# Two-layer trunk with four sequence mixers and a Strassen feed-forward block

A Trainium2 kernel in Tile, and a series of changes to it. Each change is traced through the code, then its result is given.

Each of two layers normalises `x`, runs the mixers named `ssd`, `gla`, `ret` and `fox`, merges them through gated up-projections and `w_out`, then runs a SwiGLU feed-forward. The projections split each float32 operand into a high and a low F32R tile, and `mm3` adds three TensorE products in PSUM. Weights arrive as slabs of eight 128-column blocks: DMA into a `wr` tile, then `convert` on ScalarE and VectorE into `wh` and `wl`, with `ahead` keeping one slab beyond the current one. Most feed-forward input products go through `strassen`, whose left operands also use `wh` and `wl`. Tile inserts all semaphores, and slots per tag (33 for `TT` tiles, three each for `wh` and `wl`, four for each PSUM tag) bound what is live.

## The inputs

The reference program's inputs, by name, type and shape:

~~~text
x: float32 [1, 512, 1024]
positions: int32 [1, 512]
ln1: float32 [2, 1024]
ln2: float32 [2, 1024]
w_in: float32 [2, 1024, 8220]
fox_bf: float32 [2, 4]
fox_qn: float32 [2, 64]
fox_kn: float32 [2, 64]
gla_w2: float32 [2, 16, 256]
gla_b: float32 [2, 256]
gla_norm: float32 [2, 64]
ret_norm: float32 [2, 64]
ssd_conv_w: float32 [2, 4, 768]
ssd_conv_b: float32 [2, 768]
ssd_dt_bias: float32 [2, 8]
ssd_a_log: float32 [2, 8]
ssd_d: float32 [2, 8]
ssd_norm: float32 [2, 512]
w_up_a: float32 [2, 256, 1024]
w_up_b: float32 [2, 256, 1024]
w_up_c: float32 [2, 256, 1024]
w_up_d: float32 [2, 512, 1024]
w_out: float32 [2, 1024, 1024]
w_ffn_in: float32 [2, 1024, 5632]
w_ffn_out: float32 [2, 2816, 1024]
~~~

## The kernel

This version passes the check below. Parts that the changes do not touch are left out, as marked.

~~~python
import math
from contextlib import ExitStack
import numpy as np
import concourse.bass as bass
import concourse.tile as tile
from concourse import mybir
from concourse._compat import with_exitstack
F32 = mybir.dt.float32
F32R = mybir.dt.float32r
I32 = mybir.dt.int32
AF = mybir.ActivationFunctionType
ALU = mybir.AluOpType
AX = mybir.AxisListType
PSUM = bass.MemoryType.PSUM
P = 128
S = 512
D = 1024
KD = D // P
NB = S // P
FFN = 2816
NF = FFN // P
DEPTH = 2
NH = 4
EPS = 1e-6
BIG = -3.0e38
C_FQ, C_FK, C_FV, C_FF = 0, 256, 512, 768
C_GQ, C_GK, C_GV, C_GLR, C_GR = 772, 1028, 1284, 1540, 1556
C_RQ, C_RK, C_RV, C_RG = 1812, 2068, 2324, 2580
C_Z, C_X, C_DT, C_G = 2836, 3348, 4116, 4124
SLAB = 8
AHEAD = 2
WARM = 11
TILE = 5.2
LAG = 1
PACE = (4.5, 5.0, 5.0, 7.5)
WIDE = 256 + 28
PARTS = (6, 6, 6, 4)
PLAIN = 2
FRONT = 26 * 8 + 24 + 2 * 16 + 32 * 8 + 80 + 64 + 2 * PLAIN * KD
BLOCKS = FRONT + NF * KD
TOKEN = (10, 11, 12, 25, 26, 41, 42)
SLABS = DEPTH * BLOCKS // SLAB
HK = KD // 2
H = S // 2
QUADS = DEPTH * (NF - PLAIN) // 2 * 4
LOGG = np.log(1.0 - 2.0 ** (-5.0 - np.arange(NH, dtype=np.float64)))
def _const_parts():
    i = np.arange(P)
    same = (i[:, None] // 64) == (i[None, :] // 64)
    up = (i[:, None] <= i[None, :]).astype(np.float64)
    perm = np.zeros((P, P))
    for m in range(P):
# ... lines 53 to 64 left out
    kdec = np.exp((P - 1.0 - i)[:, None] * LOGG[None, :]) * 0.125
    inv = (10000.0 ** (-np.arange(32) / 32.0))[i % 32][:, None]
    sgn = np.repeat(np.array([-1.0] * 4 + [1.0] * 8)[None, :], P, 0)
    one = np.ones((P, 1))
    exact = [
        ("uo", np.concatenate([up, np.ones((P, P))], 1)),
        ("lst", (i[:, None] > i[None, :]).astype(np.float64)),
        ("bones", same.astype(np.float64)),
        ("ubd", up * same),
        ("perm", perm),
        ("sel8", ((i[:, None] % 8 == np.arange(8)[None]) & (i[:, None] < 64)).astype(np.float64)),
        ("sel4", ((i[:, None] % 4 == np.arange(4)[None]) & (i[:, None] % 32 < 16) & (i[:, None] < 64)).astype(np.float64)),
    ]
    return exact, [
        ("ident", np.eye(P)),
# ... lines 80 to 82 left out
        ("inv", inv),
        ("sgn", sgn),
        ("blk8", (i[:, None] // 8 == np.arange(4)[None]).astype(np.float64)),
        ("blk4", (i[:, None] // 4 == np.arange(4)[None]).astype(np.float64)),
        ("eps", one * EPS),
        ("one", one),
        ("hpi", one * (math.pi / 2)),
    ]
def _layout(parts):
    off, at = {}, 0
    for n, w in parts:
        off[n] = (at, w)
        at += w
    return off, at
EXACT_OFF, EXACT_N = _layout([(n, a.shape[1]) for n, a in _const_parts()[0]])
CONST_OFF, CONST_N = _layout([(n, a.shape[1]) for n, a in _const_parts()[1]])
PAR_OFF, PAR_N = _layout([
    ("ln1", 8), ("ln2", 8), ("fqn", 1), ("fkn", 1), ("gn", 1), ("rn", 1), ("sn", 4),
    ("cw", 24), ("cb", 6), ("dsk", 4), ("b12", 12), ("alog", 8), ("w2", 256),
])
def _bits8(v):
    m, e = math.frexp(v)
    return math.ldexp(math.floor(m * 256) / 256, e)
def _two_pi_parts():
    r, out = 2 * math.pi, []
    for _ in range(3):
        c = _bits8(r)
        out.append(c)
        r -= c
    return out + [float(np.float32(r))]
@with_exitstack
def trunk(ctx: ExitStack, tc: tile.TileContext, keys, qkeys, xin, pos, wst, wsq, par, ext, cst, out):
    nc = tc.nc
    V, A, G, T = nc.vector, nc.scalar, nc.gpsimd, nc.tensor
    cp = ctx.enter_context(tc.tile_pool(name="cp", bufs=1))
    gap = [ctx.enter_context(tc.tile_pool(name="gap0", bufs=1))]
    wp = ctx.enter_context(tc.tile_pool(name="wp", bufs=3))
    gap.append(ctx.enter_context(tc.tile_pool(name="gap1", bufs=1)))
    bp = ctx.enter_context(tc.tile_pool(name="bp", bufs=1))
    np_ = ctx.enter_context(tc.tile_pool(name="np", bufs=4))
    sp = ctx.enter_context(tc.tile_pool(name="sp", bufs=3))
    pm = ctx.enter_context(tc.tile_pool(name="pm", bufs=4, space=PSUM))
    px = ctx.enter_context(tc.tile_pool(name="px", bufs=4, space=PSUM))
    uid = [0]
    def nm(s):
        uid[0] += 1
        return f"{s}{uid[0]}"
    def pad(pool, n):
        pool.tile([P, n // 4], F32, tag=nm("pad"), name=nm("pad"))
    def piece(tag, shift=0):
        t = wp.tile([P, SLAB * P + 64], F32R, tag=tag, name=nm(tag))
        return t[:, shift:shift + SLAB * P]
    pools = {}
    def phase(**bufs):
        if not pools:
            for g, n in zip(gap, (64, 256)):
                if n:
                    pad(g, n)
        st = ExitStack()
        pad(st.enter_context(tc.tile_pool(name=nm("gap"), bufs=1)), 128 if "fp" in bufs else 64)
        for n, b in bufs.items():
            pools[n] = st.enter_context(tc.tile_pool(name=nm(n), bufs=b, reuse_waits="tile"))
        return st
    def mixers():
        return phase(gp=2, vp=2, bd=1, tp=33)
    def TT(dtype=F32):
        return pools["tp"].tile([P, S], dtype, tag="t", name=nm("t"))
    def NT(dtype=F32):
        return np_.tile([P, S], dtype, tag="n", name=nm("n"))
    def FT(shape, dtype=F32):
        return pools["fp"].tile(shape, dtype, tag="f", name=nm("f"))
    def MM():
        return pm.tile([P, S], F32, tag="mm", name=nm("mm"))
    def MX():
        return px.tile([P, S], F32, tag="mx", name=nm("mx"))
    def SM(shape, tag, bufs=None):
        return sp.tile(shape, F32, tag=tag, name=nm(tag), bufs=bufs)
    def chunked(ap, n=NB):
        return ap.rearrange("p (c t) -> p c t", c=n)
    def mm(o, l, r, start, stop):
        T.matmul(o, lhsT=l, rhs=r, start=start, stop=stop, skip_group_check=True)
    def mm3(o, l, r, start, stop):
        (lh, ll), (rh, rl) = l, r
        mm(o, lh, rh, start, False)
        mm(o, lh, rl, False, False)
        mm(o, ll, rh, False, stop)
    def mm2(o, l, r, start, stop):
        pairs = [(a, r) for a in l] if isinstance(l, tuple) else [(l, b) for b in r]
        for i, (a, b) in enumerate(pairs):
            mm(o, a, b, start and i == 0, stop and i == 1)
    def split(src, hi, lo):
        A.copy(out=hi, in_=src)
        V.tensor_tensor(out=lo, in0=src, in1=hi.bitcast(F32), op=ALU.subtract)
        return hi, lo
    def split_tile(t):
        return split(t, TT(F32R), TT(F32R))
    def split_small(t, shape, tag):
        return split(t, sp.tile(shape, F32R, tag=tag + "h", name=nm(tag), bufs=1), sp.tile(shape, F32R, tag=tag + "l", name=nm(tag), bufs=1))
    seen = {"set": None, "last": None}
    def order(a, b):
        tc.add_manual_dep(a.ins, b.ins.name, mybir.DependencyInfo(mybir.DependencyClass.NoSync, mybir.DependencyReason.DATA), reason="table")
    def act(out, in_, func, **kw):
        want = {AF.Ln: "natural_log_exp_and_others", AF.Exp: "natural_log_exp_and_others", AF.Silu: "silu_and_others", AF.Sin: "silu_and_others", AF.Sigmoid: "sigmoid_and_others"}.get(func)
        pre = None
        if want and want != seen["set"]:
            pre = A.preload_act_table_set(want)
            if seen["last"] is not None:
                order(pre, seen["last"])
            seen["set"] = want
            seen["pre"] = pre
        i = A.activation(out=out, in_=in_, func=func, **kw)
        if want:
            order(i, seen["pre"])
            seen["last"] = i
        return i
    raw, ready = [], []
    cap = [SLABS]
    def load():
        n = len(raw)
        if n < SLABS:
            t = wp.tile([P, SLAB * P], F32, tag="wr", name=nm("wr"), bufs=2)
            for h in halves(n):
                nc.sync.dma_start(out=t[:, h], in_=wst[n][:, h])
            raw.append(t)
    def halves(n):
        w = SLAB * P
        return [slice(0, w // 2), slice(w // 2, w)] if n < 2 else [slice(0, w)]
    def convert():
        n = len(ready)
        if n < SLABS:
            far = n % (BLOCKS // SLAB) in TOKEN
            hi, lo = (piece("wh", 16), piece("wl", 48)) if far else (piece("wh"), piece("wl"))
            for h in halves(n):
                split(raw[n][:, h], hi[:, h], lo[:, h])
            ready.append((hi, lo))
            raw[n] = None
    def ahead(n):
        while len(ready) < min(SLABS, cap[0], n):
            if len(raw) == len(ready):
                load()
            convert()
    def block(*key, width=1):
        n = len(keys)
        if n % SLAB == 0:
            ahead(n // SLAB + AHEAD)
            if n // SLAB:
                ready[n // SLAB - 1] = None
        for i in range(width):
            keys.append(key[:-1] + (key[-1] + i * P,))
        i = n % SLAB
        hi, lo = ready[n // SLAB]
        sl = slice(i * P, (i + width) * P)
        return hi[:, sl], lo[:, sl]
    def wide(l, k):
        if k % 3 == 0:
            n = len(keys)
            assert n % SLAB == 0
            ahead(n // SLAB + AHEAD)
            keys.extend([("wide", l, k, 0)] * SLAB)
        hi, lo = ready[len(keys) // SLAB - 1]
        assert (len(keys) // SLAB - 1) % (BLOCKS // SLAB) in TOKEN
        sl = slice((k % 3) * WIDE, (k % 3 + 1) * WIDE)
        return hi[:, sl], lo[:, sl]
    scope = mixers()
    x = cp.tile([P, KD, S], F32, name="x")
    pr = cp.tile([P, DEPTH, PAR_N], F32, name="pr")
    nc.sync.dma_start(out=x[:, 0], in_=xin[:, 0])
    nc.scalar.dma_start(out=pr[:, 0], in_=par[:, 0])
    load()
    for a, b in ((1, 2), (2, 4)):
        nc.sync.dma_start(out=x[:, a:b], in_=xin[:, a:b])
    load()
    for a in (4, 6):
        nc.sync.dma_start(out=x[:, a:a + 2], in_=xin[:, a:a + 2])
    load()
    cs = cp.tile([P, CONST_N], F32, name="cs")
    cr = cp.tile([P, EXACT_N], F32R, name="cr")
    posi = []
    def constants():
        for o in range(0, EXACT_N, S):
            w = min(S, EXACT_N - o)
            t = TT()
            nc.scalar.dma_start(out=t[:, :w], in_=ext[:, o:o + w])
            G.tensor_copy(out=cr[:, o:o + w], in_=t[:, :w])
        nc.scalar.dma_start(out=cs, in_=cst)
        posi.append(TT(I32))
        nc.scalar.dma_start(out=posi[0], in_=pos)
        nc.scalar.dma_start(out=pr[:, 1:], in_=par[:, 1:])
    warm = TT()
    G.memset(warm, 0.0)
# ... lines 273 to 275 left out
    def C(n):
        o, w = CONST_OFF[n]
        return cs[:, o:o + w]
    def R(n):
        o, w = EXACT_OFF[n]
        return cr[:, o:o + w]
    ident = C("ident")
    lst, bones, ubd, perm, uo = (R(n) for n in ("lst", "bones", "ubd", "perm", "uo"))
    sel8 = R("sel8").rearrange("p (g r) -> p r g", g=2)
    sel4 = R("sel4")
    U, ones = uo[:, :P], uo[:, P:2 * P]
    Uf = U.bitcast(F32)
    dret = C("dret").rearrange("p (h t) -> p h t", h=NH)
    qdec = C("qdec").rearrange("p (h t) -> p h t", h=2)
    kdec = C("kdec")
    eps, one, hpi = C("eps"), C("one"), C("hpi")
    cosT = cp.tile([P, S], F32, name="cosT")
    sinT = cp.tile([P, S], F32, name="sinT")
    def rotary():
        ang = TT()
        V.tensor_copy(out=ang, in_=posi.pop())
        V.tensor_scalar(out=ang, in0=ang, scalar1=C("inv"), scalar2=None, op0=ALU.mult)
        n = TT()
        V.tensor_scalar(out=n, in0=ang, scalar1=1.0 / (2 * math.pi), scalar2=12582912.0, op0=ALU.mult, op1=ALU.add)
        V.tensor_scalar(out=n, in0=n, scalar1=-12582912.0, scalar2=None, op0=ALU.add)
        for c in _two_pi_parts():
            V.scalar_tensor_tensor(out=ang, in0=n, scalar=-c, in1=ang, op0=ALU.mult, op1=ALU.add)
        V.tensor_scalar(out=ang, in0=ang, scalar1=3.1415925, scalar2=-3.1415925, op0=ALU.min, op1=ALU.max)
        act(out=sinT, in_=ang, func=AF.Sin)
        act(out=n, in_=ang, func=AF.Abs)
        act(out=cosT, in_=n, func=AF.Sin, scale=-1.0, bias=hpi)
    def newton(r, total, width, a=None):
        a = TT() if a is None else a
        V.scalar_tensor_tensor(out=a, in0=total, scalar=width * EPS, in1=r, op0=ALU.add, op1=ALU.mult)
        V.scalar_tensor_tensor(out=a, in0=a, scalar=-0.5 / width, in1=r, op0=ALU.mult, op1=ALU.mult)
        V.scalar_tensor_tensor(out=r, in0=a, scalar=1.5, in1=r, op0=ALU.add, op1=ALU.mult)
    def rstd_of(total, width):
        r = NT()
        act(out=r, in_=total, func=AF.Ln, scale=1.0 / width, bias=eps)
        act(out=r, in_=r, func=AF.Exp, scale=-0.5)
        newton(r, total, width, NT())
        return r
    class Norm:
        def __init__(self, gain, shift=0):
            self.gain = gain
            self.hi, self.lo = (self.room(t, shift) for t in ("xh", "xl"))
            self.part = []
        def room(self, tag, shift):
            t = bp.tile([P, KD * S + P // 2], F32R, tag=tag, name=nm(tag))
            return t[:, shift:shift + KD * S].rearrange("p (k s) -> p k s", k=KD)
        def __getitem__(self, k):
            return self.hi[:, k], self.lo[:, k]
        def feed(self, k, squares=True):
            g = self.gain[:, k:k + 1]
            act(out=self.hi[:, k], in_=x[:, k], func=AF.Copy, scale=g)
            V.scalar_tensor_tensor(out=self.lo[:, k], in0=x[:, k], scalar=g, in1=self.hi[:, k].bitcast(F32), op0=ALU.mult, op1=ALU.subtract)
            if squares:
                self.square(k)
        def square(self, k):
            last = k == KD - 1
            sq = NT()
            act(out=sq, in_=x[:, k], func=AF.Square)
            if k < 2:
                self.part.append(sq)
            else:
                e = G if k % 2 else V
# ... lines 342 to 345 left out
        def rstd(self, tokens=False):
            ps = MM()
            mm2(ps, ones, split(self.sum, NT(F32R), NT(F32R)), True, True)
            if tokens:
                pt = MM()
                for tb in range(NB):
                    mm(pt[:, tb:tb + 1], self.sum[:, tb * P:(tb + 1) * P], one, True, True)
            self.r = rstd_of(ps, D)
            if tokens:
                self.rt = SM([P, NB], "rt", 1)
                act(out=self.rt, in_=pt[:, :NB], func=AF.Ln, scale=1.0 / D, bias=eps)
                act(out=self.rt, in_=self.rt, func=AF.Exp, scale=-0.5)
                newton(self.rt, pt[:, :NB], D, SM([P, NB], "rta", 1))
    def group(name, l, cols, src, nk, hook=None):
        ps = [MX() for _ in cols]
        for k in range(nk):
            if hook and k == 4:
                hook()
            for i, c in enumerate(cols):
                mm3(ps[i], block(name, l, k, c), src[k], k == 0, k == nk - 1)
        return ps
    def proj(name, l, c, src, nk):
        ps = MM()
        for k in range(nk):
            mm3(ps, block(name, l, k, c), src[k], k == 0, k == nk - 1)
        return ps
    def layer(l, n1, scope):
        sbd = pools["bd"].tile([P, 7, 2, P], F32, name=nm("sbd"))
        G.memset(sbd, 0.0)
        gp, vp = pools["gp"], pools["vp"]
        cap[0] = len(keys) // SLAB + FRONT // SLAB
        def PR(n):
            o, w = PAR_OFF[n]
            return pr[:, l, o:o + w]
        fill = []
        owed = [0.0]
        def pull(us):
            owed[0] += us
            while owed[0] > 0 and fill:
                cost, f = fill.pop(0)
                f()
                owed[0] -= cost
        def drain(gen, us):
            for want in gen:
                pull(us * (1 if want is None else want))
        def mix(a, b):
            n = max(len(a), len(b))
            return [t for i in range(n) for l_ in (a, b) for t in l_[i:i + 1]]
        xs = [None] * 6
        sz = [None] * 4
        cw, cb = PR("cw"), PR("cb")
        def conv(i, src):
            c = TT()
            V.tensor_scalar(out=c, in0=src, scalar1=cw[:, 18 + i:19 + i], scalar2=cb[:, i:i + 1], op0=ALU.mult, op1=ALU.add)
            for d in (1, 2, 3):
                kk = 3 - d
                V.scalar_tensor_tensor(out=c[:, d:], in0=src[:, :S - d], scalar=cw[:, kk * 6 + i:kk * 6 + i + 1], in1=c[:, d:], op0=ALU.mult, op1=ALU.add)
            act(out=c, in_=c, func=AF.Silu)
            xs[i] = c
        def scaled(ps, scale=None):
            t = TT()
            if scale is None:
                V.tensor_tensor(out=t, in0=ps, in1=n1.r, op=ALU.mult)
            else:
                V.scalar_tensor_tensor(out=t, in0=ps, scalar=scale, in1=n1.r, op0=ALU.mult, op1=ALU.mult)
            return t
        def first():
            for k in range(KD):
                n1.square(k)
            constants()
# ... lines 416 to 426 left out
        def keep(dst, i, c, scale=None):
            def go():
                dst[i] = scaled(proj("w_in", l, c, n1, KD), scale)
            return TILE, go
        def tokmajor(dst, c, stacked=False):
            st = {}
            def go(half):
                def f():
                    if half == 0:
                        if not stacked:
                            dst.append(vp.tile([P, NB, 256], F32, tag="v", name=nm("v")))
                        st["ps"] = [MM(), MM()]
                    for k in range(4 * half, 4 * half + 4):
                        w = block("w_in", l, k, c, width=2)
                        assert (len(keys) - 1) // SLAB % (BLOCKS // SLAB) in TOKEN
                        for tb in range(NB):
                            ts = slice(tb * P, (tb + 1) * P)
                            o = st["ps"][tb // 2][:, (tb % 2) * 256:(tb % 2) * 256 + 256]
                            mm3(o, (n1.hi[:, k, ts], n1.lo[:, k, ts]), w, k == 0 and tb % 2 == 0, k == KD - 1)
                    if half:
                        for tb in range(NB):
                            v, rt = st["ps"][tb // 2][:, (tb % 2) * 256:(tb % 2) * 256 + 256], n1.rt[:, tb:tb + 1]
                            if stacked:
                                t = TT(F32R).rearrange("p (h s d) -> p h s d", h=NH, s=2)
                                v = v.rearrange("p (h d) -> p h d", h=NH)
                                act(out=t[:, :, 0], in_=v, func=AF.Copy, scale=rt)
                                V.scalar_tensor_tensor(out=t[:, :, 1], in0=v, scalar=rt, in1=t[:, :, 0].bitcast(F32), op0=ALU.mult, op1=ALU.subtract)
                                dst.append(t)
                            else:
                                act(out=dst[0][:, tb], in_=v, func=AF.Copy, scale=rt)
# ... lines 457 to 460 left out
        gv = [vp.tile([P, NB, 256], F32, tag="v", name=nm("v"))]
# ... lines 462 to 498 left out
        glrT = sp.tile([96, S], F32R, tag="glrT", name=nm("glrT"), bufs=1)
        G.memset(glrT.bitcast(F32), 1.0)
        w2 = sp.tile([96, 256], F32R, tag="w2", name=nm("w2"), bufs=1)
        A.copy(out=w2, in_=PR("w2")[:96])
        V.tensor_tensor(out=w2[64:], in0=PR("w2")[64:96], in1=w2[64:].bitcast(F32), op=ALU.subtract)
        ps = MX()
        for tb in range(NB):
# ... lines 506 to 511 left out
        for tb in range(1, NB):
            V.tensor_tensor(out=lfp[:, tb], in0=lfp[:, tb - 1], in1=lf[:, tb - 1], op=ALU.add)
        dts = split_small(dta, [P, NB, 8], "dts")
        def stacked_rows(ps, n, blocks):
            t, r = TT(), TT(F32R)
            if n < 32:
                V.memset(t[:32], 0.0)
            V.tensor_tensor(out=chunked(t[:n]), in0=ps[:n, :P].unsqueeze(1).broadcast_to([n, NB, P]), in1=C(blocks)[:n].unsqueeze(2).broadcast_to([n, NB, P]), op=ALU.mult)
            G.memset(r[64:].bitcast(F32), 0.0)
            A.copy(out=r[:32], in_=t[:32])
            V.tensor_tensor(out=r[32:64], in0=t[:32], in1=r[:32].bitcast(F32), op=ALU.subtract)
            return r
        def headnorm(pos_, gain, gates_, res):
            sq = []
            for po in pos_:
# ... lines 527 to 531 left out
            for q in sq:
                ps = MX()
                mm2(ps, bones, q, True, True)
                pn.append(ps)
            yield
# ... lines 537 to 547 left out
        def ssd():
# ... lines 549 to 566 left out
            for ps in pcb:
                t = TT()
                V.tensor_tensor(out=chunked(t), in0=chunked(ps), in1=Uf.unsqueeze(1).broadcast_to([P, NB, P]), op=ALU.mult)
                cbm.append(t)
            yield
            ps = MX()
# ... lines 573 to 576 left out
            ps = MX()
            mm(ps[:32, :P], dta.rearrange("p c h -> p (c h)"), Uf, True, True)
            rows = stacked_rows(ps, 32, "blk8")
            sel = TT(F32R)
            G.tensor_copy(out=sel.rearrange("p (r g n) -> p r g n", r=4, g=2), in_=sel8.unsqueeze(3).broadcast_to([P, 4, 2, 64]))
            xdt, xdw = [], []
            for c in range(NB):
# ... lines 584 to 586 left out
                t = TT()
                V.tensor_tensor(out=chunked(t, 8), in0=chunked(ps, 8), in1=dt[:, c].unsqueeze(2).broadcast_to([P, 8, 64]), op=ALU.mult)
                xdt.append(t)
                if c < NB - 1:
                    w = TT()
                    G.tensor_tensor(out=chunked(w, 8), in0=chunked(t, 8), in1=wend[:, c].unsqueeze(2).broadcast_to([P, 8, 64]), op=ALU.mult)
                    xdw.append(w)
                if c % 2:
# ... lines 595 to 598 left out
            for c in range(NB - 1):
# ... lines 600 to 606 left out
                else:
                    V.tensor_tensor(out=chunked(t, 4), in0=chunked(prev, 4), in1=dec[:, c].unsqueeze(2).broadcast_to([P, 4, 64]), op=ALU.mult)
                    V.tensor_tensor(out=t, in0=t, in1=ps[:, :256], op=ALU.add)
                prev = t
                hst[c + 1] = t
            ce = []
            for r in range(4):
                ps = MX()
                mm(ps[:, P:], sel[:, r * P:(r + 1) * P], rows[:, P:], True, True)
                t = TT()
                act(out=t[:, P:], in_=ps[:, P:], func=AF.Exp)
                G.tensor_tensor(out=t[:, P:], in0=t[:, P:], in1=Ct[:, P:], op=ALU.mult)
                ce.append(t)
                if r % 2:
                    yield
            for i in range(4):
                yd[i] = TT()
            def spread(hf, g):
                us = []
                for cc in range(2):
                    c = 2 * hf + cc
                    u = []
                    for e, src in zip((V, G), dts):
                        t = TT(F32R)
                        e.tensor_tensor(out=chunked(t), in0=Uf.unsqueeze(1).broadcast_to([P, 4, P]), in1=src[:, c, 4 * g:4 * g + 4].bitcast(F32).unsqueeze(2).broadcast_to([P, 4, P]), op=ALU.mult)
                        u.append(t)
                    us.append(tuple(u))
                return us
            def decays(hf, g, us):
                ms = []
                for cc in range(2):
                    c = 2 * hf + cc
                    ps = MX()
                    mm2(ps, lst, us[cc], True, True)
                    t = TT()
                    act(out=t, in_=ps, func=AF.Exp)
                    V.tensor_tensor(out=chunked(t), in0=chunked(t), in1=cbm[g][:, c * P:(c + 1) * P].unsqueeze(1).broadcast_to([P, 4, P]), op=ALU.mult)
                    ms.append(t)
                return ms
            def output(hf, g, ms):
                gs = slice(64 * g, 64 * g + 64)
                po = MX()
                pv = po.rearrange("p (i c t) -> p i c t", i=2, c=2)
                cells = [(cc, ii, hh) for cc in range(2) for ii in range(2) for hh in range(2)]
                def out_of(cc, ii, hh):
                    return pv[64 * hh:64 * hh + 64, ii, cc]
                for cc, ii, hh in cells:
                    r = 2 * ii + hh
                    hd = 4 * g + r
                    mm(out_of(cc, ii, hh), xdt[2 * hf + cc][:, hd * 64:(hd + 1) * 64], ms[cc][:, r * P:(r + 1) * P], cc == 0 and ii == 0, False)
                cells = [x for x in cells if 2 * hf + x[0] > 0]
                for cc, ii, hh in cells:
                    r = 2 * ii + hh
                    c = 2 * hf + cc
                    mm(out_of(cc, ii, hh), hst[c][gs, r * 64:(r + 1) * 64], ce[r][gs, c * P:(c + 1) * P], False, (cc, ii) == cells[-1][:2])
                for ii in range(2):
                    i = 2 * g + ii
                    ts = slice(hf * 256, hf * 256 + 256)
                    V.scalar_tensor_tensor(out=yd[i][:, ts], in0=xs[i][:, ts], scalar=PR("dsk")[:, i:i + 1], in1=po[:, ii * 256:(ii + 1) * 256], op0=ALU.mult, op1=ALU.add)
            units = [(hf, g) for hf in range(2) for g in range(2)]
            us = spread(*units[0])
            ms = None
            for n in range(5):
                nxt = decays(*units[n], us) if n < 4 else None
                if n < 3:
                    us = spread(*units[n + 1])
                yield
                if n:
                    output(*units[n - 1], ms)
                ms = nxt
            for i in range(4):
                G.tensor_tensor(out=yd[i], in0=yd[i], in1=sz[i], op=ALU.mult)
# ... lines 679 to 883 left out
        def fox_squares():
            for t in fq + fk:
                u = TT()
                act(out=u, in_=t, func=AF.Square)
                fsq.append(split_tile(u))
        cq = SM([P, 16], "cq", 1)
        frows = []
        def fox_sums():
            ps = MX()
            mm(ps[:, :16], Uf, lf.rearrange("p c h -> p (c h)"), True, False)
            mm(ps[:, :16], ones.bitcast(F32), lfp.rearrange("p c h -> p (c h)"), False, True)
            V.tensor_copy(out=cq, in_=ps[:, :16])
        def fox_rows():
            ps = MX()
            T.transpose(ps[:16, :P], cq, ident)
            frows.append(stacked_rows(ps, 16, "blk4"))
        def fox():
# ... lines 901 to 938 left out
            def score(j, half, qb):
                hd = 2 * j + half
                hs = slice(64 * half, 64 * half + 64)
                W = (qb + 1) * P
# ... lines 943 to 973 left out
            def finish(hd, po, t):
                hs = slice(64 * (hd % 2), 64 * (hd % 2) + 64)
                u = TT()
                A.copy(out=u[:64], in_=po[64:])
                V.tensor_tensor(out=t[hs], in0=po[:64], in1=u[:64], op=ALU.add)
                if hd % 2:
                    ya[hd // 2] = split_tile(t)
# ... lines 981 to 1013 left out
            def go(i, c):
                def f():
                    tiles.append(scaled(proj("w_in", l, c, n1, KD)))
                    if i == len(cols) - 1:
                        for t in tiles:
                            act(out=t, in_=t, func=AF.Silu)
                return f
            return [(TILE, go(i, c)) for i, c in enumerate(cols)]
        def gate_quad(b, q):
            st = {}
            def go(i):
                def f():
                    if i == 0:
                        st["t"] = gp.tile([P, 4, S], F32, tag="g", name=nm("g"))
                        gates.setdefault(b, []).append(st["t"])
                    ps = proj("w_in", l, C_G + b * D + (4 * q + i) * P, n1, KD)
                    V.tensor_tensor(out=st["t"][:, i], in0=ps, in1=n1.r, op=ALU.mult)
                    if i == 3:
                        act(out=st["t"], in_=st["t"], func=AF.Sigmoid)
                return f
            return [(TILE, go(i)) for i in range(4)]
        def ups(b, ys_, name, quad, first, last):
            def go(d):
                def f():
                    ps = MM()
                    for k, y in enumerate(ys_):
                        mm3(ps, block(name, l, k, d * P), y, k == 0, k == len(ys_) - 1)
                    sgm = gates[b][quad][:, d % 4]
                    t = TT()
                    V.tensor_tensor(out=t, in0=ps, in1=sgm, op=ALU.mult)
                    if first:
                        merged.append(t)
                    else:
                        (V if last else G).tensor_tensor(out=merged[d], in0=merged[d], in1=t, op=ALU.add)
                    if last:
                        merged[d] = split_tile(merged[d])
                return f
            return [(0.65 * len(ys_), go(d)) for d in range(4 * quad, 4 * quad + 4)]
        def up_of(b, q):
            ys_, name = {0: (ya, "w_up_a"), 1: (yb, "w_up_b"), 2: (yc, "w_up_c"), 3: (yd, "w_up_d")}[b]
            return ups(b, ys_, name, q, b == 3, b == 0)
# ... lines 1055 to 1066 left out
        drain(fox(), PACE[3])
        fill += mix(gate_quad(0, 1), up_of(0, 0)) + up_of(0, 1)
        pull(1e9)
        n2 = Norm(PR("ln2"), 16)
        def resid(ps, d, norm):
            V.tensor_tensor(out=x[:, d], in0=ps, in1=x[:, d], op=ALU.add)
            if norm is not None:
                norm.feed(d)
        m = merged
        for i, ps in enumerate(group("w_out", l, [P * d for d in range(4)], m, KD)):
            resid(ps, i, n2)
        for d in range(4, KD):
            resid(proj("w_out", l, P * d, m, KD), d, n2)
        merged.clear()
        gates.clear()
        scope.close()
        scope = phase(tq=1, ep=8, rp=5, g0=1, lp=2, g1=1, fp=9)
        pad(pools["g0"], 64)
        pad(pools["g1"], 384)
        last = l == DEPTH - 1
        tb_ = {n: tuple(pools["tq"].tile([P, HK, H], F32R, tag=n + h, name=nm(n + h)) for h in "hl") for n in ("t1", "t2", "t3")}
        tb_["t4"] = n2.hi[:, :HK, H:], n2.lo[:, :HK, H:]
        tb_["b11"] = n2.hi[:, :HK, :H], n2.lo[:, :HK, :H]
        tb_["b21"] = n2.hi[:, HK:, :H], n2.lo[:, HK:, :H]
        tb_["b22"] = n2.hi[:, HK:, H:], n2.lo[:, HK:, H:]
        def sums():
            g = PR("ln2")
            xg = []
            for k in range(0, KD, 2):
                t = FT([P, 2, S])
                for i in range(2):
                    act(out=t[:, i], in_=x[:, k + i], func=AF.Copy, scale=g[:, k + i:k + i + 1])
                xg.append(t)
            one_, two = slice(0, H), slice(H, S)
            def make(n, f):
                t = FT([P, HK, H])
                for i in range(2):
                    a, b = f(i)
                    V.tensor_tensor(out=t[:, 2 * i:2 * i + 2], in0=a, in1=b, op=ALU.subtract)
                split(t, *tb_[n])
                return t
            t1 = make("t1", lambda i: (xg[i][:, :, two], xg[i][:, :, one_]))
            t2 = make("t2", lambda i: (xg[2 + i][:, :, two], t1[:, 2 * i:2 * i + 2]))
            make("t3", lambda i: (xg[2 + i][:, :, two], xg[i][:, :, two]))
            make("t4", lambda i: (xg[2 + i][:, :, one_], t2[:, 2 * i:2 * i + 2]))
        RIGHT = {1: "b11", 2: "b21", 3: "b22", 4: "t4", 5: "t1", 6: "t2", 7: "t3"}
        LATE = (1, 2, 4)
        OF = {1: "11", 2: "12", 4: "22"}
        def strassen(units):
# ... lines 1116 to 1125 left out
            def load(u):
                for q, (dk, dm) in (("11", (0, 0)), ("12", (HK, 0)), ("21", (0, 1)), ("22", (HK, 1))):
                    if q == "22":
                        t = wp.tile([P, SLAB * P], F32, tag="wr", name=nm("wr"), bufs=2)
                    else:
                        t = pools["rp"].tile([P, SLAB * P], F32, tag="rq", name=nm("rq"))
                    j = len(qkeys) // SLAB
                    for base in (0, FFN):
                        qkeys.extend([("w_ffn_in", l, k + dk, base + (units[u] + dm) * P) for k in range(HK)])
                    nc.sync.dma_start(out=t, in_=wsq[j])
                    st[u][q] = t, j
            def sub(o, a, b, op=ALU.subtract):
                V.tensor_tensor(out=o, in0=a, in1=b, op=op)
                return o
            def LT():
                return pools["lp"].tile([P, SLAB * P], F32R, tag="l", name=nm("l"))
            def early(u, p):
                t, j = st[u][OF[p]]
                lo = piece("wl", 32)
                A.activation(out=lo, in_=t, func=AF.Copy, scale=-1.0)
                G.dma_start(out=lo, in_=wsq[j], accum_op=ALU.add)
                st[u]["lo", p] = lo
            def prep(u, p):
                s = st[u]
                hi = piece("wh")
                if p in LATE:
                    A.copy(out=hi, in_=s[OF[p]][0])
                    s[p] = hi, s.pop(("lo", p))
                    return
                a11, a12, a21, a22 = (s[q][0] for q in ("11", "12", "21", "22"))
                if p == 6:
                    s1 = wp.tile([P, SLAB * P], F32, tag="wr", name=nm("wr"), bufs=2)
                    s["s1"] = sub(s1, a21, a22, ALU.add)
                    sub(a21, a11, a21)
                    sub(a11, s1, a11)
                    s[p] = split(a11, hi, LT())
                    if u + 1 < len(units):
                        load(u + 1)
                    return
                if p == 3:
                    sub(a12, a12, a11)
                t = {5: s["s1"], 7: a21, 3: a12}[p]
                s[p] = split(t, hi, LT())
            done_ = {"early": 0, "prep": 0}
            def upto(what, n, f, want):
                while done_[what] < min(n, len(stream)):
                    u, p = stream[done_[what]]
                    done_[what] += 1
                    if want(p):
                        f(u, p)
            def begin(i):
                if i < 0:
                    if not done_["early"]:
                        load(0)
                    upto("early", -i, early, lambda p: p in LATE)
                    return
                upto("prep", i + 3, prep, lambda p: True)
                upto("early", i + 6, early, lambda p: p in LATE)
            def product(u, p):
                s = st[u]
                hi, lo = s.pop(p)
                if p in (1, 2, 5):
                    s["abc"[(1, 2, 5).index(p)]] = [MM(), MM()] if p == 1 else [MX(), MX()]
                bank = s["b" if p == 2 else "c" if p in (3, 5) else "a"]
                rh, rl = tb_[RIGHT[p]]
                for g in range(2):
                    for k in range(HK):
                        sl = slice((HK * g + k) * P, (HK * g + k + 1) * P)
                        mm3(bank[g][:, :H], (hi[:, sl], lo[:, sl]), (rh[:, k], rl[:, k]), p in (1, 2, 5) and k == 0, k == HK - 1)
            def collect(u, p, have):
                s = st[u]
                left, right = slice(0, H), slice(H, S)
                def copy(n):
                    for g in range(2):
                        s[n, g] = pools["ep"].tile([P, H], F32, tag="e", name=nm("e"))
                        A.copy(out=s[n, g], in_=s["a"][g][:, :H])
                def plus(n, bank, i, cols):
                    for g in range(2):
                        V.tensor_tensor(out=s["t"][g][:, i, cols], in0=s[bank][g][:, :H], in1=s.pop((n, g)), op=ALU.add)
# ... lines 1205 to 1218 left out
            def run():
                for i, (u, p) in enumerate(stream):
                    begin(i)
                    if i >= len(stream) - 2:
                        ahead(len(keys) // SLAB + AHEAD - len(stream) + 1 + i)
                    product(u, p)
                    collect(u, p, None)
                assert done_["prep"] == len(stream)
            return begin, run
        acts = []
        def swiglu(a, u):
            V.tensor_tensor(out=a, in0=a, in1=n2.r.unsqueeze(1).broadcast_to([P, 2, S]), op=ALU.mult)
            act(out=a, in_=a, func=AF.Silu)
            V.tensor_tensor(out=a, in0=a, in1=u, op=ALU.mult)
            hi, lo = split(a, FT([P, 2, S], F32R), FT([P, 2, S], F32R))
            acts.extend((hi[:, i], lo[:, i]) for i in range(2))
        def ready_for(n):
            m = PLAIN if n == 0 else sum(PARTS[:n])
            return strassen(list(range(m, sum(PARTS[:n + 1]), 2)))
        nn = None
        begin, run = ready_for(0)
        def hook():
            sums()
            begin(-2)
        ps4 = group("w_ffn_in", l, [0, FFN, P, FFN + P], n2, KD, hook)
        n2.rstd()
        a, u = FT([P, 2, S]), FT([P, 2, S])
        for i in range(2):
            V.tensor_tensor(out=a[:, i], in0=ps4[2 * i], in1=n2.r, op=ALU.mult)
            A.copy(out=u[:, i], in_=ps4[2 * i + 1])
        act(out=a, in_=a, func=AF.Silu)
        V.tensor_tensor(out=a, in0=a, in1=u, op=ALU.mult)
        hi, lo = split(a, FT([P, 2, S], F32R), FT([P, 2, S], F32R))
        acts.extend((hi[:, i], lo[:, i]) for i in range(2))
        for part, n in enumerate(PARTS):
            end = part == len(PARTS) - 1
            cap[0] = len(keys) // SLAB + n + (FRONT // SLAB if end and not last else 0)
            run()
            if end and not last:
                o, w = PAR_OFF["ln1"]
                nn = Norm(pr[:, l + 1, o:o + w])
            k0 = sum(PARTS[:part])
            def done(ps, d):
                t = FT([P, 2, S])[:, 0]
                V.tensor_tensor(out=t, in0=ps, in1=n2.r, op=ALU.mult)
                V.tensor_tensor(out=x[:, d], in0=x[:, d], in1=t, op=ALU.add)
                if end and not last:
                    nn.feed(d)
                elif end:
                    nc.sync.dma_start(out=out[:, d], in_=x[:, d])
            ps4 = [MX() for _ in range(4)]
            for k in range(n):
                for i in range(4):
                    mm3(ps4[i], block("w_ffn_out", l, k0 + k, P * i), acts[k], k == 0, k == n - 1)
            if not end:
                begin, run = ready_for(part + 1)
                begin(-1)
            for i in range(4):
                done(ps4[i], i)
            for d in range(4, KD):
                ps = MM()
                for k in range(n):
                    mm3(ps, block("w_ffn_out", l, k0 + k, P * d), acts[k], k == 0, k == n - 1)
                done(ps, d)
                if d == 5 and not end:
                    begin(-2)
            acts.clear()
        scope.close()
        return nn
    o, w = PAR_OFF["ln1"]
    n1 = Norm(pr[:, 0, o:o + w])
    for k in range(KD):
        if k in (0, 2):
            ahead(k // 2 + 1)
        n1.feed(k, False)
    for l in range(DEPTH):
        n1 = layer(l, n1, scope if l == 0 else mixers())
    assert len(keys) == SLABS * SLAB and len(qkeys) == QUADS * SLAB, (len(keys), SLABS * SLAB, len(qkeys), QUADS * SLAB)
def _params(inp):
    f = np.float32
    par = np.zeros((P, DEPTH, PAR_N), f)
    def put(l, n, a):
        o, w = PAR_OFF[n]
        par[:a.shape[0], l, o:o + w] = a
    def col(v):
        return v.reshape(-1, P).T
    for l in range(DEPTH):
        put(l, "ln1", col(inp["ln1"][l]))
        put(l, "ln2", col(inp["ln2"][l]))
        for n, s in (("fqn", "fox_qn"), ("fkn", "fox_kn"), ("gn", "gla_norm"), ("rn", "ret_norm")):
            put(l, n, np.tile(inp[s][l], 2)[:, None])
# ... lines 1310 to 1320 left out
def kernel(**inputs):
# ... lines 1322 to 1329 left out
    aps = {n: nc.dram_tensor(f"in_{n}_dram", list(s), t, kind="ExternalInput").ap() for n, (s, t) in shapes.items()}
    out = nc.dram_tensor("out_0_dram", [P, KD, S], F32, kind="ExternalOutput").ap()
# ... lines 1332 to 1358 left out
~~~

## The check

Each version is built for the chip and then run in the instruction-level simulator with its race detector on. The run must end, and the outputs must be finite and agree with the reference within bounds. A version can fail by a data race (a PSUM bank conflict among them), a semaphore race, a deadlock, NaN or inf, wrong values, a read of memory that it has not written, or a refusal by the build. The simulator fills memory that was never written with NaN and refuses most reads of bytes that still belong to an earlier tile. Tile gives a tile its slot at its first write; tiles of one tag take their slots in the order in which the code first writes them, while other ready work may be reordered; a deadlock over slots is found when the kernel is built.

## Change 1, to the kernel above

~~~diff
--- before.py
+++ after.py
@@ -38,7 +38,6 @@
 PLAIN = 2
 FRONT = 26 * 8 + 24 + 2 * 16 + 32 * 8 + 80 + 64 + 2 * PLAIN * KD
 BLOCKS = FRONT + NF * KD
-TOKEN = (10, 11, 12, 25, 26, 41, 42)
 SLABS = DEPTH * BLOCKS // SLAB
 HK = KD // 2
 H = S // 2
@@ -210,8 +209,8 @@
     def convert():
         n = len(ready)
         if n < SLABS:
-            far = n % (BLOCKS // SLAB) in TOKEN
-            hi, lo = (piece("wh", 16), piece("wl", 48)) if far else (piece("wh"), piece("wl"))
+            hi = wp.tile([P, SLAB * P], F32R, tag="wh", name=nm("wh"))
+            lo = wp.tile([P, SLAB * P], F32R, tag="wl", name=nm("wl"))
             for h in halves(n):
                 split(raw[n][:, h], hi[:, h], lo[:, h])
             ready.append((hi, lo))
@@ -240,7 +239,6 @@
             ahead(n // SLAB + AHEAD)
             keys.extend([("wide", l, k, 0)] * SLAB)
         hi, lo = ready[len(keys) // SLAB - 1]
-        assert (len(keys) // SLAB - 1) % (BLOCKS // SLAB) in TOKEN
         sl = slice((k % 3) * WIDE, (k % 3 + 1) * WIDE)
         return hi[:, sl], lo[:, sl]
     scope = mixers()
@@ -257,7 +255,7 @@
     load()
     cs = cp.tile([P, CONST_N], F32, name="cs")
     cr = cp.tile([P, EXACT_N], F32R, name="cr")
-    posi = []
+    posi = cp.tile([P, S], I32, name="posi")
     def constants():
         for o in range(0, EXACT_N, S):
             w = min(S, EXACT_N - o)
@@ -265,8 +263,7 @@
             nc.scalar.dma_start(out=t[:, :w], in_=ext[:, o:o + w])
             G.tensor_copy(out=cr[:, o:o + w], in_=t[:, :w])
         nc.scalar.dma_start(out=cs, in_=cst)
-        posi.append(TT(I32))
-        nc.scalar.dma_start(out=posi[0], in_=pos)
+        nc.scalar.dma_start(out=posi, in_=pos)
         nc.scalar.dma_start(out=pr[:, 1:], in_=par[:, 1:])
     warm = TT()
     G.memset(warm, 0.0)
@@ -293,7 +290,7 @@
     sinT = cp.tile([P, S], F32, name="sinT")
     def rotary():
         ang = TT()
-        V.tensor_copy(out=ang, in_=posi.pop())
+        V.tensor_copy(out=ang, in_=posi)
         V.tensor_scalar(out=ang, in0=ang, scalar1=C("inv"), scalar2=None, op0=ALU.mult)
         n = TT()
         V.tensor_scalar(out=n, in0=ang, scalar1=1.0 / (2 * math.pi), scalar2=12582912.0, op0=ALU.mult, op1=ALU.add)
@@ -316,13 +313,11 @@
         newton(r, total, width, NT())
         return r
     class Norm:
-        def __init__(self, gain, shift=0):
+        def __init__(self, gain):
             self.gain = gain
-            self.hi, self.lo = (self.room(t, shift) for t in ("xh", "xl"))
+            self.hi = bp.tile([P, KD, S], F32R, tag="xh", name=nm("xh"))
+            self.lo = bp.tile([P, KD, S], F32R, tag="xl", name=nm("xl"))
             self.part = []
-        def room(self, tag, shift):
-            t = bp.tile([P, KD * S + P // 2], F32R, tag=tag, name=nm(tag))
-            return t[:, shift:shift + KD * S].rearrange("p (k s) -> p k s", k=KD)
         def __getitem__(self, k):
             return self.hi[:, k], self.lo[:, k]
         def feed(self, k, squares=True):
@@ -438,7 +433,6 @@
                         st["ps"] = [MM(), MM()]
                     for k in range(4 * half, 4 * half + 4):
                         w = block("w_in", l, k, c, width=2)
-                        assert (len(keys) - 1) // SLAB % (BLOCKS // SLAB) in TOKEN
                         for tb in range(NB):
                             ts = slice(tb * P, (tb + 1) * P)
                             o = st["ps"][tb // 2][:, (tb % 2) * 256:(tb % 2) * 256 + 256]
@@ -1067,7 +1061,7 @@
         drain(fox(), PACE[3])
         fill += mix(gate_quad(0, 1), up_of(0, 0)) + up_of(0, 1)
         pull(1e9)
-        n2 = Norm(PR("ln2"), 16)
+        n2 = Norm(PR("ln2"))
         def resid(ps, d, norm):
             V.tensor_tensor(out=x[:, d], in0=ps, in1=x[:, d], op=ALU.add)
             if norm is not None:
@@ -1080,9 +1074,7 @@
         merged.clear()
         gates.clear()
         scope.close()
-        scope = phase(tq=1, ep=8, rp=5, g0=1, lp=2, g1=1, fp=9)
-        pad(pools["g0"], 64)
-        pad(pools["g1"], 384)
+        scope = phase(tq=1, ep=8, rp=5, lp=2, fp=9)
         last = l == DEPTH - 1
         tb_ = {n: tuple(pools["tq"].tile([P, HK, H], F32R, tag=n + h, name=nm(n + h)) for h in "hl") for n in ("t1", "t2", "t3")}
         tb_["t4"] = n2.hi[:, :HK, H:], n2.lo[:, :HK, H:]
@@ -1141,13 +1133,13 @@
                 return pools["lp"].tile([P, SLAB * P], F32R, tag="l", name=nm("l"))
             def early(u, p):
                 t, j = st[u][OF[p]]
-                lo = piece("wl", 32)
+                lo = wp.tile([P, SLAB * P], F32R, tag="wl", name=nm("wl"))
                 A.activation(out=lo, in_=t, func=AF.Copy, scale=-1.0)
                 G.dma_start(out=lo, in_=wsq[j], accum_op=ALU.add)
                 st[u]["lo", p] = lo
             def prep(u, p):
                 s = st[u]
-                hi = piece("wh")
+                hi = wp.tile([P, SLAB * P], F32R, tag="wh", name=nm("wh"))
                 if p in LATE:
                     A.copy(out=hi, in_=s[OF[p]][0])
                     s[p] = hi, s.pop(("lo", p))
@@ -1175,9 +1167,8 @@
                         f(u, p)
             def begin(i):
                 if i < 0:
-                    if not done_["early"]:
-                        load(0)
-                    upto("early", -i, early, lambda p: p in LATE)
+                    load(0)
+                    upto("early", 2, early, lambda p: p in LATE)
                     return
                 upto("prep", i + 3, prep, lambda p: True)
                 upto("early", i + 6, early, lambda p: p in LATE)
@@ -1239,7 +1230,7 @@
         begin, run = ready_for(0)
         def hook():
             sums()
-            begin(-2)
+            begin(-1)
         ps4 = group("w_ffn_in", l, [0, FFN, P, FFN + P], n2, KD, hook)
         n2.rstd()
         a, u = FT([P, 2, S]), FT([P, 2, S])
@@ -1280,8 +1271,6 @@
                 for k in range(n):
                     mm3(ps, block("w_ffn_out", l, k0 + k, P * d), acts[k], k == 0, k == n - 1)
                 done(ps, d)
-                if d == 5 and not end:
-                    begin(-2)
             acts.clear()
         scope.close()
         return nn
~~~

The change drops the shifted and padded tile allocations, gives `posi` its own tile in `cp`, and has one `begin(-1)` per Strassen run load and prepare two `early` entries at once. Two things are to be checked: whether the `wl` slots let the remaining `w_ffn_out` slabs convert while `early` tiles wait, and whether `load(0)` runs exactly once for each `strassen` call.

`wp` gives tag `wl` three slots. `upto("early", 2, ...)` walks two entries of `stream`, so at most two `early` tiles wait for `run()`. Every part that calls `begin(-1)` has six slabs of `w_ffn_out`. By then the `ps4` loop has issued three slabs and `ahead` has converted a fourth. The early tiles take the slots of slabs two and three, slab five takes that of slab four, and slab six that of slab five. Each wait ends with matmuls that need nothing from the waiting slab: slab four feeds column 4 and two blocks of column 5, two of four `MM` tiles. At `hook` two of four slabs are used, and the fourth takes the third's slot. Quadrant "22" holds one `wr` slot, and the other passes raw slabs singly. Conversion goes on.

`load(0)` now has no guard. `hook` runs only at `k == 4`, for `ready_for(0)`. Each later `ready_for(part + 1)` is followed by one `begin(-1)`, and the call at `d == 5` is gone. `run()` passes only `i >= 0`. Each of four `strassen` objects therefore loads unit 0 once.

Verdict: it passes the check.

Result: the version passed the check.

## Change 2, to the kernel above

~~~diff
--- before.py
+++ after.py
@@ -73,6 +73,7 @@
         ("ubd", up * same),
         ("perm", perm),
         ("sel8", ((i[:, None] % 8 == np.arange(8)[None]) & (i[:, None] < 64)).astype(np.float64)),
+        ("selc", ((i[:, None] % 32 // 4 == np.arange(8)[None]) & (i[:, None] < 64)).astype(np.float64)),
         ("sel4", ((i[:, None] % 4 == np.arange(4)[None]) & (i[:, None] % 32 < 16) & (i[:, None] < 64)).astype(np.float64)),
     ]
     return exact, [
@@ -83,6 +84,7 @@
         ("inv", inv),
         ("sgn", sgn),
         ("blk8", (i[:, None] // 8 == np.arange(4)[None]).astype(np.float64)),
+        ("blkc", np.where(i < 64, 1.0, -1.0)[:, None] * (i[:, None] % 4 == np.arange(4)[None])),
         ("blk4", (i[:, None] // 4 == np.arange(4)[None]).astype(np.float64)),
         ("eps", one * EPS),
         ("one", one),
@@ -282,7 +284,7 @@
     ident = C("ident")
     lst, bones, ubd, perm, uo = (R(n) for n in ("lst", "bones", "ubd", "perm", "uo"))
     sel8 = R("sel8").rearrange("p (g r) -> p r g", g=2)
-    sel4 = R("sel4")
+    sel4, selc = R("sel4"), R("selc")
     U, ones = uo[:, :P], uo[:, P:2 * P]
     Uf = U.bitcast(F32)
     dret = C("dret").rearrange("p (h t) -> p h t", h=NH)
@@ -512,12 +514,15 @@
         for tb in range(1, NB):
             V.tensor_tensor(out=lfp[:, tb], in0=lfp[:, tb - 1], in1=lf[:, tb - 1], op=ALU.add)
         dts = split_small(dta, [P, NB, 8], "dts")
-        def stacked_rows(ps, n, blocks):
+        def stacked_rows(ps, n, blocks, low=None):
             t, r = TT(), TT(F32R)
             if n < 32:
                 V.memset(t[:32], 0.0)
             V.tensor_tensor(out=chunked(t[:n]), in0=ps[:n, :P].unsqueeze(1).broadcast_to([n, NB, P]), in1=C(blocks)[:n].unsqueeze(2).broadcast_to([n, NB, P]), op=ALU.mult)
-            G.memset(r[64:].bitcast(F32), 0.0)
+            if low is None:
+                G.memset(r[64:].bitcast(F32), 0.0)
+            else:
+                G.tensor_copy(out=chunked(r[64:]), in_=C(low)[64:].unsqueeze(2).broadcast_to([64, NB, P]))
             A.copy(out=r[:32], in_=t[:32])
             V.tensor_tensor(out=r[32:64], in0=t[:32], in1=r[:32].bitcast(F32), op=ALU.subtract)
             return r
@@ -577,6 +582,15 @@
             ps = MX()
             mm(ps[:32, :P], dta.rearrange("p c h -> p (c h)"), Uf, True, True)
             rows = stacked_rows(ps, 32, "blk8")
+            heads = stacked_rows(ps, 32, "blkc", "blkc")
+            ch, cl = (sp.tile([32, P], F32R, tag=n, name=nm(n), bufs=1) for n in ("csh", "csl"))
+            split(ps[:32, :P], ch, cl)
+            pick = [TT(F32R), TT(F32R)]
+            for n, t in enumerate(pick):
+                part = selc[:, 4 * n:4 * n + 4]
+                G.tensor_copy(out=chunked(t[:64]), in_=part[:64].bitcast(F32).unsqueeze(2).broadcast_to([64, NB, P]))
+                for e, a, b in ((V, 64, ch), (G, 96, cl)):
+                    e.tensor_tensor(out=chunked(t[a:a + 32]), in0=part[:32].bitcast(F32).unsqueeze(2).broadcast_to([32, NB, P]), in1=b.bitcast(F32).unsqueeze(1).broadcast_to([32, NB, P]), op=ALU.mult)
             sel = TT(F32R)
             G.tensor_copy(out=sel.rearrange("p (r g n) -> p r g n", r=4, g=2), in_=sel8.unsqueeze(3).broadcast_to([P, 4, 2, 64]))
             xdt, xdw = [], []
@@ -621,26 +635,16 @@
                     yield
             for i in range(4):
                 yd[i] = TT()
-            def spread(hf, g):
-                us = []
-                for cc in range(2):
-                    c = 2 * hf + cc
-                    u = []
-                    for e, src in zip((V, G), dts):
-                        t = TT(F32R)
-                        e.tensor_tensor(out=chunked(t), in0=Uf.unsqueeze(1).broadcast_to([P, 4, P]), in1=src[:, c, 4 * g:4 * g + 4].bitcast(F32).unsqueeze(2).broadcast_to([P, 4, P]), op=ALU.mult)
-                        u.append(t)
-                    us.append(tuple(u))
-                return us
-            def decays(hf, g, us):
+            def decays(hf, g):
                 ms = []
                 for cc in range(2):
                     c = 2 * hf + cc
                     ps = MX()
-                    mm2(ps, lst, us[cc], True, True)
+                    n = 2 * c + g
+                    mm(ps, pick[n // 4][:, n % 4 * P:n % 4 * P + P], heads, True, True)
                     t = TT()
                     act(out=t, in_=ps, func=AF.Exp)
-                    V.tensor_tensor(out=chunked(t), in0=chunked(t), in1=cbm[g][:, c * P:(c + 1) * P].unsqueeze(1).broadcast_to([P, 4, P]), op=ALU.mult)
+                    V.scalar_tensor_tensor(out=chunked(t), in0=chunked(t), scalar=1.0, in1=cbm[g][:, c * P:(c + 1) * P].unsqueeze(1).broadcast_to([P, 4, P]), op0=ALU.min, op1=ALU.mult)
                     ms.append(t)
                 return ms
             def output(hf, g, ms):
@@ -664,12 +668,9 @@
                     ts = slice(hf * 256, hf * 256 + 256)
                     V.scalar_tensor_tensor(out=yd[i][:, ts], in0=xs[i][:, ts], scalar=PR("dsk")[:, i:i + 1], in1=po[:, ii * 256:(ii + 1) * 256], op0=ALU.mult, op1=ALU.add)
             units = [(hf, g) for hf in range(2) for g in range(2)]
-            us = spread(*units[0])
             ms = None
             for n in range(5):
-                nxt = decays(*units[n], us) if n < 4 else None
-                if n < 3:
-                    us = spread(*units[n + 1])
+                nxt = decays(*units[n]) if n < 4 else None
                 yield
                 if n:
                     output(*units[n - 1], ms)
~~~

The change forms the SSD decay exponents as differences of cumulative sums through one matmul of `pick` and `heads`, and caps the exponential at 1 afterwards instead of building `spread` tiles. Two things are to be checked: whether `Exp` in `decays` stays finite for the entries above zero that the later `ALU.min` caps, and whether SBUF holds `csh`, `csl` and the wider constants in every phase.

`heads` holds each head's cumulative sum of `dta` at t, and `pick` subtracts the sum at s through the -1 rows of `blkc`. Entry (s, t) is thus cum_t - cum_s. For t at or after s this is a decay, at most zero. For t before s the sign turns, and the entry is the whole fall between t and s, over as many as 127 tokens. The old product of `lst` and `Uf` gave exactly zero there, so no printed line bounds that fall.

`act(out=t, in_=ps, func=AF.Exp)` reads the PSUM tile directly. Float32 `Exp` overflows above about 88.7, which a fall of 0.7 a token passes in the far corner. Infinity is written to `t` before `ALU.min` runs, and the check fails on it. Arithmetically the minimum of infinity and 1 is 1, and the zero of `cbm` would then remove it, but the check has already failed at the infinity.

In SBUF, `csh` and `csl` add 512 bytes each and the constants 48. The feed-forward pools total 98,880 bytes against 99,392 for the mixers. This place does not decide: the failure is at `Exp`.

Verdict: it produces NaN or inf.

Result: the version produced NaN or inf.

~~~text
NonfiniteError: dt.float32@mx208_1128_set:[[512, 128], [1, 512]]_acted has 3670 nonfinite elements, 5.5999755859375%
~~~

## Change 3, to the kernel above

~~~diff
--- before.py
+++ after.py
@@ -73,6 +73,7 @@
         ("ubd", up * same),
         ("perm", perm),
         ("sel8", ((i[:, None] % 8 == np.arange(8)[None]) & (i[:, None] < 64)).astype(np.float64)),
+        ("selc", ((i[:, None] % 32 // 4 == np.arange(8)[None]) & (i[:, None] < 64)).astype(np.float64)),
         ("sel4", ((i[:, None] % 4 == np.arange(4)[None]) & (i[:, None] % 32 < 16) & (i[:, None] < 64)).astype(np.float64)),
     ]
     return exact, [
@@ -83,6 +84,7 @@
         ("inv", inv),
         ("sgn", sgn),
         ("blk8", (i[:, None] // 8 == np.arange(4)[None]).astype(np.float64)),
+        ("blkc", np.where(i < 64, 1.0, -1.0)[:, None] * (i[:, None] % 4 == np.arange(4)[None])),
         ("blk4", (i[:, None] // 4 == np.arange(4)[None]).astype(np.float64)),
         ("eps", one * EPS),
         ("one", one),
@@ -135,7 +137,7 @@
     pools = {}
     def phase(**bufs):
         if not pools:
-            for g, n in zip(gap, (64, 256)):
+            for g, n in zip(gap, (32, 256)):
                 if n:
                     pad(g, n)
         st = ExitStack()
@@ -282,7 +284,7 @@
     ident = C("ident")
     lst, bones, ubd, perm, uo = (R(n) for n in ("lst", "bones", "ubd", "perm", "uo"))
     sel8 = R("sel8").rearrange("p (g r) -> p r g", g=2)
-    sel4 = R("sel4")
+    sel4, selc = R("sel4"), R("selc")
     U, ones = uo[:, :P], uo[:, P:2 * P]
     Uf = U.bitcast(F32)
     dret = C("dret").rearrange("p (h t) -> p h t", h=NH)
@@ -512,12 +514,15 @@
         for tb in range(1, NB):
             V.tensor_tensor(out=lfp[:, tb], in0=lfp[:, tb - 1], in1=lf[:, tb - 1], op=ALU.add)
         dts = split_small(dta, [P, NB, 8], "dts")
-        def stacked_rows(ps, n, blocks):
+        def stacked_rows(ps, n, blocks, low=None):
             t, r = TT(), TT(F32R)
             if n < 32:
                 V.memset(t[:32], 0.0)
             V.tensor_tensor(out=chunked(t[:n]), in0=ps[:n, :P].unsqueeze(1).broadcast_to([n, NB, P]), in1=C(blocks)[:n].unsqueeze(2).broadcast_to([n, NB, P]), op=ALU.mult)
-            G.memset(r[64:].bitcast(F32), 0.0)
+            if low is None:
+                G.memset(r[64:].bitcast(F32), 0.0)
+            else:
+                G.tensor_copy(out=chunked(r[64:]), in_=C(low)[64:].unsqueeze(2).broadcast_to([64, NB, P]))
             A.copy(out=r[:32], in_=t[:32])
             V.tensor_tensor(out=r[32:64], in0=t[:32], in1=r[:32].bitcast(F32), op=ALU.subtract)
             return r
@@ -577,6 +582,15 @@
             ps = MX()
             mm(ps[:32, :P], dta.rearrange("p c h -> p (c h)"), Uf, True, True)
             rows = stacked_rows(ps, 32, "blk8")
+            heads = stacked_rows(ps, 32, "blkc", "blkc")
+            ch, cl = (sp.tile([32, P], F32R, tag=n, name=nm(n), bufs=1) for n in ("csh", "csl"))
+            split(ps[:32, :P], ch, cl)
+            pick = [TT(F32R), TT(F32R)]
+            for n, t in enumerate(pick):
+                part = selc[:, 4 * n:4 * n + 4]
+                G.tensor_copy(out=chunked(t[:64]), in_=part[:64].bitcast(F32).unsqueeze(2).broadcast_to([64, NB, P]))
+                for e, a, b in ((V, 64, ch), (G, 96, cl)):
+                    e.tensor_tensor(out=chunked(t[a:a + 32]), in0=part[:32].bitcast(F32).unsqueeze(2).broadcast_to([32, NB, P]), in1=b.bitcast(F32).unsqueeze(1).broadcast_to([32, NB, P]), op=ALU.mult)
             sel = TT(F32R)
             G.tensor_copy(out=sel.rearrange("p (r g n) -> p r g n", r=4, g=2), in_=sel8.unsqueeze(3).broadcast_to([P, 4, 2, 64]))
             xdt, xdw = [], []
@@ -621,25 +635,16 @@
                     yield
             for i in range(4):
                 yd[i] = TT()
-            def spread(hf, g):
-                us = []
-                for cc in range(2):
-                    c = 2 * hf + cc
-                    u = []
-                    for e, src in zip((V, G), dts):
-                        t = TT(F32R)
-                        e.tensor_tensor(out=chunked(t), in0=Uf.unsqueeze(1).broadcast_to([P, 4, P]), in1=src[:, c, 4 * g:4 * g + 4].bitcast(F32).unsqueeze(2).broadcast_to([P, 4, P]), op=ALU.mult)
-                        u.append(t)
-                    us.append(tuple(u))
-                return us
-            def decays(hf, g, us):
+            def decays(hf, g):
                 ms = []
                 for cc in range(2):
                     c = 2 * hf + cc
                     ps = MX()
-                    mm2(ps, lst, us[cc], True, True)
+                    n = 2 * c + g
+                    mm(ps, pick[n // 4][:, n % 4 * P:n % 4 * P + P], heads, True, True)
                     t = TT()
-                    act(out=t, in_=ps, func=AF.Exp)
+                    V.tensor_scalar(out=t, in0=ps, scalar1=0.0, scalar2=None, op0=ALU.min)
+                    act(out=t, in_=t, func=AF.Exp)
                     V.tensor_tensor(out=chunked(t), in0=chunked(t), in1=cbm[g][:, c * P:(c + 1) * P].unsqueeze(1).broadcast_to([P, 4, P]), op=ALU.mult)
                     ms.append(t)
                 return ms
@@ -664,12 +669,9 @@
                     ts = slice(hf * 256, hf * 256 + 256)
                     V.scalar_tensor_tensor(out=yd[i][:, ts], in0=xs[i][:, ts], scalar=PR("dsk")[:, i:i + 1], in1=po[:, ii * 256:(ii + 1) * 256], op0=ALU.mult, op1=ALU.add)
             units = [(hf, g) for hf in range(2) for g in range(2)]
-            us = spread(*units[0])
             ms = None
             for n in range(5):
-                nxt = decays(*units[n], us) if n < 4 else None
-                if n < 3:
-                    us = spread(*units[n + 1])
+                nxt = decays(*units[n]) if n < 4 else None
                 yield
                 if n:
                     output(*units[n - 1], ms)
@@ -1080,9 +1082,7 @@
         merged.clear()
         gates.clear()
         scope.close()
-        scope = phase(tq=1, ep=8, rp=5, g0=1, lp=2, g1=1, fp=9)
-        pad(pools["g0"], 64)
-        pad(pools["g1"], 384)
+        scope = phase(tq=1, ep=8, rp=5, lp=2, fp=9)
         last = l == DEPTH - 1
         tb_ = {n: tuple(pools["tq"].tile([P, HK, H], F32R, tag=n + h, name=nm(n + h)) for h in "hl") for n in ("t1", "t2", "t3")}
         tb_["t4"] = n2.hi[:, :HK, H:], n2.lo[:, :HK, H:]
@@ -1141,13 +1141,13 @@
                 return pools["lp"].tile([P, SLAB * P], F32R, tag="l", name=nm("l"))
             def early(u, p):
                 t, j = st[u][OF[p]]
-                lo = piece("wl", 32)
+                lo = wp.tile([P, SLAB * P], F32R, tag="wl", name=nm("wl"))
                 A.activation(out=lo, in_=t, func=AF.Copy, scale=-1.0)
                 G.dma_start(out=lo, in_=wsq[j], accum_op=ALU.add)
                 st[u]["lo", p] = lo
             def prep(u, p):
                 s = st[u]
-                hi = piece("wh")
+                hi = wp.tile([P, SLAB * P], F32R, tag="wh", name=nm("wh"))
                 if p in LATE:
                     A.copy(out=hi, in_=s[OF[p]][0])
                     s[p] = hi, s.pop(("lo", p))
~~~

The change computes SSD decays from `pick` and `heads` in one matmul, clamping exponents at zero before `Exp`, and removes or shrinks several pads and the `piece` calls in `early` and `prep`. Two things are to be checked: whether the `tp` slots suffice while `heads` and both `pick` tiles stay live, and whether the product gives the right difference of cumulative sums for each chunk and head.

In the unit loop the old code held, at the yield of `n == 2`, four `spread` tiles, four `ms` tiles and two `yd` tiles, ten beside `xdt`, `hst` and `ce`. Now `heads` and two `pick` tiles replace the four, which makes at most nine. Before the loop the three new tiles stand beside `rows`, `sel`, `Ct` and three `xdw` tiles, nine where the old code had six, while no `ms` or `yd` is yet written. The yields are unchanged, so `fill` runs at the same points. The fullest point that the printed code shows, the unit loop, falls by at least one, so the 33 `tp` slots cover this.

Row 8c+h of the sums is chunk c, head h. `selc` gives column block j of `pick` the rows 4j to 4j+3, and `n = 2 * c + g` makes these heads 4g to 4g+3 of chunk c. `blkc` keeps, in block q of `heads`, the rows with i % 4 == q. Rows 0 to 63 add the high and low sum at t. Rows 64 to 127 carry -1 in `heads` against `ch` and `cl` in `pick`, subtracting the sum at s. The result is the sum over (s, t], as `lst` and `Uf` gave. For t before s the clamp at 0.0 makes `Exp` 1, and `cbm` is zero there, since it was multiplied by `Uf`.

Verdict: it passes the check.

Result: the version passed the check.

## Change 4, on top of change 3

~~~diff
--- before.py
+++ after.py
@@ -1082,7 +1082,9 @@
         merged.clear()
         gates.clear()
         scope.close()
-        scope = phase(tq=1, ep=8, rp=5, lp=2, fp=9)
+        scope = phase(tq=1, ep=8, rp=5, g0=1, lp=2, g1=1, fp=9)
+        pad(pools["g0"], 64)
+        pad(pools["g1"], 384)
         last = l == DEPTH - 1
         tb_ = {n: tuple(pools["tq"].tile([P, HK, H], F32R, tag=n + h, name=nm(n + h)) for h in "hl") for n in ("t1", "t2", "t3")}
         tb_["t4"] = n2.hi[:, :HK, H:], n2.lo[:, :HK, H:]
@@ -1141,13 +1143,13 @@
                 return pools["lp"].tile([P, SLAB * P], F32R, tag="l", name=nm("l"))
             def early(u, p):
                 t, j = st[u][OF[p]]
-                lo = wp.tile([P, SLAB * P], F32R, tag="wl", name=nm("wl"))
+                lo = piece("wl", 32)
                 A.activation(out=lo, in_=t, func=AF.Copy, scale=-1.0)
                 G.dma_start(out=lo, in_=wsq[j], accum_op=ALU.add)
                 st[u]["lo", p] = lo
             def prep(u, p):
                 s = st[u]
-                hi = wp.tile([P, SLAB * P], F32R, tag="wh", name=nm("wh"))
+                hi = piece("wh")
                 if p in LATE:
                     A.copy(out=hi, in_=s[OF[p]][0])
                     s[p] = hi, s.pop(("lo", p))
@@ -1175,9 +1177,8 @@
                         f(u, p)
             def begin(i):
                 if i < 0:
-                    if not done_["early"]:
-                        load(0)
-                    upto("early", -i, early, lambda p: p in LATE)
+                    load(0)
+                    upto("early", 2, early, lambda p: p in LATE)
                     return
                 upto("prep", i + 3, prep, lambda p: True)
                 upto("early", i + 6, early, lambda p: p in LATE)
@@ -1239,7 +1240,7 @@
         begin, run = ready_for(0)
         def hook():
             sums()
-            begin(-2)
+            begin(-1)
         ps4 = group("w_ffn_in", l, [0, FFN, P, FFN + P], n2, KD, hook)
         n2.rstd()
         a, u = FT([P, 2, S]), FT([P, 2, S])
@@ -1280,8 +1281,6 @@
                 for k in range(n):
                     mm3(ps, block("w_ffn_out", l, k0 + k, P * d), acts[k], k == 0, k == n - 1)
                 done(ps, d)
-                if d == 5 and not end:
-                    begin(-2)
             acts.clear()
         scope.close()
         return nn
~~~

The change restores the `g0` and `g1` pads and the `piece` allocations in `early` and `prep`, and replaces the staged `begin` calls with one that prepares two `early` entries. Two things are to be checked: whether SBUF holds the feed-forward pools with the pads beside `csh` and `csl`, and whether the `wl` slots let the remaining `w_ffn_out` slabs convert while `early` tiles wait.

Per partition the feed-forward pools take 24,576 bytes for `tq`, 8,192 for `ep`, 20,480 for `rp`, 8,192 for `lp`, 36,864 for `fp`, and 64 + 384 + 128 of padding: 98,880. The mixer phase, closed before they open, takes 16,384 + 8,192 + 7,168 + 67,584 + 64 = 99,392 beside the same `csh` and `csl`, and this diff leaves it alone. `convert` already sizes `wh` and `wl` slots through `piece`, so `early` and `prep` enlarge nothing. The mixer phase stays the larger, so SBUF holds.

`upto("early", 2, ...)` lets `early` tiles hold at most two of the three `wl` slots before `run()`. At `begin(-1)` a part of six slabs has issued three and converted a fourth. The early tiles take the slots of slabs two and three, slab five waits for slab four's matmuls, and slab six for slab five's. Those matmuls need no later slab, and their four `MM` slots suffice. At `hook` the fourth plain slab follows the third likewise. With the `d == 5` call gone, each `strassen` gets one negative `begin`, so the unguarded `load(0)` runs once.

Verdict: it passes the check.

Result: the version passed the check.
